# A change to a kernel

A Trainium2 kernel in raw Bass. Each change is traced through the code before it is run; then its result is given, and at the end why.

## The inputs

From the reference program:

~~~python
D_MODEL = 1024
BATCH = 1
SEQ = 256
DEPTH = 1
GRID_W = 64
CTX_LEN = 256
A_HEADS = 8
A_HEAD_DIM = 64
D_A = A_HEADS * A_HEAD_DIM
LORA_W = 64
LORA_A = 64
LORA_G = 128
B_HEADS = 8
B_HEAD_DIM = 64
D_B = B_HEADS * B_HEAD_DIM
WIN_H = 8
WIN_W = 16
N_EXPERTS = 16
N_GROUPS = 4
EXPERTS_PER_GROUP = N_EXPERTS // N_GROUPS
TOP_K = 2
D_EXPERT = 512
RMS_EPS = 1e-6
GN_EPS = 64e-5
IN_SPLITS = (D_A, D_A, D_A, 2 * LORA_W, 2 * LORA_A, LORA_G, D_B, D_B, D_B, D_MODEL, D_MODEL)
IN_COLS = sum(IN_SPLITS)
IN_OFFSETS = tuple(int(o) for o in np.cumsum(IN_SPLITS)[:-1])
DEPTH_2 = 2
HEAD_DIM = 64
Q_BLOCK = 128
MIX_W = 256
N_BRANCH = 4
SB_HEADS = 4
NSA_HEADS = 4
NSA_GATES = 3
CMP_LEN = 32
CMP_STRIDE = 16
SEL_LEN = 64
SEL_TOPK = 16
WINDOW = 512
RET_HEADS = 4
RET_CHUNK = 128
GLA_HEADS = 4
GLA_DK = 32
GLA_DV = 64
GLA_LOWRANK = 16
GLA_TAU = 16.0
GLA_CHUNK = 64
PEER_HEADS = 8
N_KEYS = 128
N_EXPERTS_2 = N_KEYS * N_KEYS
PEER_TOPK = 16
PEER_QDIM = 256
PEER_BLOCK = 128
LN_EPS = 1e-5
def setup_inputs(seed=0):
    out = dict(first_inputs(seed))
    for name, value in second_inputs(seed + 1).items():
        if name != "x":
            out[name + "_2"] = value
    return out
def setup_inputs(seed=0):
    import zlib
    import numpy as np
    out = dict(_drawn_inputs(seed))
    spreads = {}
    factors = {'rw_w_lora_b': 4.612,
     'rw_k_a': 3.291,
     'rw_ln_g': 3.457,
     'rw_ln_b': 5.805,
     'na_q_g': 6.798,
     'na_k_g': 8.0,
     'na_rpb': 3.301,
     'nsa_cmp_pos_2': 5.32,
     'ret_gn_g_2': 26.851,
     'ret_gn_b_2': 25.591,
     'gla_w_alpha_2': 4.84,
     'gla_b_alpha_2': 8.0,
     'gla_norm_g_2': 24.931,
     'nsa_cmp_wk_2': 3.187}
    for name, (base, spread) in spreads.items():
        noise = np.random.default_rng([zlib.crc32(name.encode()), seed]).standard_normal(out[name].shape)
        drawn = base * np.exp(spread * noise) if base else spread * noise
        out[name] = jnp.asarray(drawn.astype(out[name].dtype))
    for name, factor in factors.items():
        out[name] = (out[name] * factor).astype(out[name].dtype)
    return out
~~~

## The kernel

This version passes the check below. Parts that the changes do not touch are left out, as marked.

~~~python
from contextlib import ExitStack
import numpy as np
import concourse.bass as bass
from concourse import mybir
F32 = mybir.dt.float32
F32R = mybir.dt.float32r
U32 = mybir.dt.uint32
I32 = mybir.dt.int32
ALU = mybir.AluOpType
ACT = mybir.ActivationFunctionType
AX = mybir.AxisListType.X
P = 128
D = 1024
# ... lines 14 to 23 left out
PAIRS = NH // 2
CH = 64
# ... lines 26 to 32 left out
class Stage:
    def __init__(self, nc, name):
        self.nc, self.name, self.sems, self.count = nc, name, {}, {}
    def __getitem__(self, what):
        if what not in self.sems:
            self.sems[what] = self.nc.alloc_semaphore(f"{self.name}_{what}")
            self.count[what] = 0
        return self.sems[what]
    def wait(self, eng, what, n):
        if n > 0:
            eng.wait_ge(self[what], n)
    def link(self, eng, ins, what):
        ins.then_inc(self[what], 1)
        self.count[what] += 1
        eng.wait_ge(self[what], self.count[what])
    def close(self, C):
        C.past += list(self.sems.values())
class Core:
    def __init__(self, nc, ctx):
        self.nc, self.ctx, self.past = nc, ctx, []
        self.bank = [ctx.enter_context(nc.psum_tensor(f"bank{i}", [P, 512], F32)) for i in range(8)]
# ... lines 54 to 58 left out
    def keep(self, name, shape, dt=F32):
        return self.ctx.enter_context(self.nc.sbuf_tensor(name, shape, dt))
def constants_square():
# ... lines 62 to 64 left out
    out["ident"] = (i == j)
# ... lines 66 to 89 left out
def product(pe, out, terms):
    for n, (lhsT, rhs) in enumerate(terms):
        ins = pe.matmul(out, lhsT, rhs, start=(n == 0), stop=(n == len(terms) - 1))
# ... lines 93 to 101 left out
    for src, high, low in pairs:
        act.activation(high, src, ACT.Copy).then_inc(S["acts_high"], 1)
def split_low(S, dve, pairs):
    for n, (src, high, low) in enumerate(pairs):
# ... lines 106 to 109 left out
def linear(C, name, tiles, jobs, kt=KT, extra=None, ahead=(), lead=None, head=None, ring=RING, beside=None, few=None, scales=None, rates=None):
    nc = C.nc
    S = Stage(nc, name)
    by = []
    for j, job in enumerate(jobs):
        by.append("v" if job[9] is not None or (job[8] is None and j % 2) else "a")
    upto = {e: [sum(b == e for b in by[:j + 1]) for j in range(len(jobs))] for e in "av"}
    last = {job[0]: j + 1 for j, job in enumerate(jobs)}
    of_tile = [[j for j, job in enumerate(jobs) if job[0] == n] for n in range(len(tiles))]
# ... lines 119 to 125 left out
    before = [max((i for i in range(j) if home[i] == home[j]), default=None) for j in range(len(jobs))]
# ... lines 127 to 134 left out
    def where(j):
        _, _, cols, turned, _, _, n, _, _, _ = jobs[j]
        return C.bank[home[j]][0:cols if turned else n, 0:n if turned else cols]
    with ExitStack() as local:
        w2 = local.enter_context(nc.sbuf_tensor(name + "_halves", [P, 2, 2, TILE], F32R)) if any(halves) else None
        with nc.Block() as block:
            @block.sync
            def _(sp):
                head[0](S, sp)
                for n, src in enumerate(tiles):
# ... lines 145 to 161 left out
            def _(pe):
                def term(j, k):
                    tile, c0, cols, turned, acts, t0, n, _, _, _ = jobs[j]
                    w = [w2[:, nth[tile] % 2, i, :].rearrange("p (k c) -> p k c", k=kt)[:, k, c0:c0 + cols]
                         for i in range(2)]
                    x = [acts[i][:, k, t0:t0 + n] for i in range(2)]
                    a, b = (w, x) if turned else (x, w)
# ... lines 169 to 213 left out
            def _(dve):
                def low(i):
                    n = split_at[i]
                    for q, c in enumerate(COLUMNS):
# ... lines 218 to 255 left out
def opening(C, A, consts, mod, M, g1, gc, xT, xc, xn, T):
# ... lines 257 to 261 left out
    def loads(S, sp):
        for dst, src in ((M["cond"][:, :, :], A["cond"]), (M["bias"][:, :], A["mod_b"])):
            sp.dma_start(dst, src).then_inc(S["small"], 16)
        sp.dma_start(xc[:, :, :], A["ctxT"]).then_inc(S["x"], 16)
        for dst, src in early:
            sp.dma_start(dst, src).then_inc(S["x"], 16)
        for n, t in enumerate(order):
# ... lines 269 to 271 left out
    def sums(S, pe):
# ... lines 273 to 280 left out
        def turn(n):
# ... lines 282 to 286 left out
            ins.then_inc(S["turned"], 1)
# ... lines 288 to 319 left out
    def gains(S, dve):
# ... lines 321 to 323 left out
        dve.tensor_tensor(T["pair"], C.sq["ident"][:, 0:2], C.sq["ident"][:, 64:66], ALU.add).then_inc(S["pair"], 1)
# ... lines 325 to 334 left out
        for i, at in enumerate((MOD_FIRST, 0)):
            dve.wait_ge(S["turned"], HALF * (i + 1))
# ... lines 337 to 352 left out
def head_scales(C, Z, Q, kk, held, root, jobs, masks, biases):
    bank = C.bank
# ... lines 355 to 367 left out
    def sums(S, pe, tile, emptied):
        for g, group in enumerate(GROUPS):
# ... lines 370 to 392 left out
    def squares(S, act, tile, filled):
        for g, group in enumerate(GROUPS):
            if tile == SUMS_AT[g] - 1:
                for n in group:
# ... lines 397 to 401 left out
                    elif n < 6:
# ... lines 403 to 411 left out
    def scaled(S, dve, tile):
# ... lines 413 to 419 left out
        for g, group in enumerate(GROUPS):
# ... lines 421 to 423 left out
            for n in group:
# ... lines 425 to 432 left out
                elif n < 6:
# ... lines 434 to 451 left out
def first_rates(C, Z, F, loras, kk, jobs):
    half = lambda i: slice(CH * i, CH * i + CH)
    tok = lambda d: slice(P * d, P * d + P)
    def loads(S, sp):
        sp.wait_ge(S["low"], RATES_AT)
        for dst, src in loras:
            sp.dma_start(dst, src).then_inc(S["lora"], 16)
    def products(S, pe, tile, filled):
        def project(d):
            r = half(d)
            product(pe, C.bank[3][:, :], [(Z["lw"][r, tok(d)], F["wb"][r, :]), (C.sq["ones"][r, :], F["w0"][r, :])])\
                .then_inc(S["first_wl"], 1)
        def rates(d):
            r = half(d)
            for p in range(PAIRS):
                ins = pe.matmul(C.bank[6 + d][:, p * P:(p + 1) * P], F["ab"][r, p * P:(p + 1) * P], Z["la"][r, tok(d)],
# ... lines 468 to 496 left out
    def blends(S, dve, tile, filled):
# ... lines 498 to 503 left out
        for d in range(2):
# ... lines 505 to 508 left out
            dve.tensor_tensor(F["bb"][:, d, :, :], F["a"][:, d, :, :], kk[:, :, tok(d)], ALU.mult)
            dve.wait_ge(S["first_rate"], d + 1)
            dve.tensor_tensor(F["kn"][:, d, :, :], F["kn"][:, d, :, :], Z["k"][:, :, tok(d)], ALU.mult)
# ... lines 512 to 514 left out
        ins = pe.matmul(C.bank[d][:, p * P:(p + 1) * P], F["sig"][:, d, p * P:(p + 1) * P], C.sq[SIDES[d] + "_in"],
                        start=True, stop=True)
    ins.then_inc(S["logs"], 1)
def first_decays(C, S, act, F, d):
    act.wait_ge(S["logs"], d + 1)
    for dst, scale in ((F["ein"], 1.0), (F["eneg"], -1.0)):
        act.activation(dst[:, d, :, :].rearrange("p a c -> p (a c)"), C.bank[d][:, :], ACT.Exp, scale=scale)\
           .then_inc(S["decays"], 1)
def first_queries(S, dve, F, kk, d):
    parts = lambda a: a.rearrange("p a (c t) -> p a c t", c=2)
    query, key, grown = parts(F["qr"][:, d, :, 0:P]), parts(kk[:, :, P * d:P * d + P]), parts(F["ein"][:, d, :, :])
# ... lines 526 to 531 left out
    dve.tensor_tensor(F["kn"][:, d, :, :], F["kn"][:, d, :, :], F["eneg"][:, d, :, :], ALU.mult)
def first_keys(S, pool, F, d):
    pool.wait_ge(S["decays"], 2 * d + 2)
    pool.tensor_tensor(F["bb"][:, d, :, :], F["bb"][:, d, :, :], F["eneg"][:, d, :, :], ALU.mult)
def delta(C, Z, W, B):
    nc = C.nc
    STEPS = 4
    stages = [Stage(nc, f"delta{n}") for n in range(STEPS)]
    UN = 2 * NH
    SQ = 5
    CC = 2
    bank = C.bank
    def tile(n, d):
        return (1, 0, 3, 2)[n] if d else n
    def tok(n, d):
# ... lines 547 to 549 left out
    def half(i):
        return slice(CH * i, CH * i + CH)
    def cols(h):
        return slice(HD * h, HD * h + HD)
    def units(a, d):
        return a[:, d * NH:(d + 1) * NH]
    F = W["first"]
    qr, btok, ktok = F["qr"], B["btok"], B["ktok"]
    bb, kn = [F["bb"]] + 3 * [B["bb"]], [F["kn"]] + 3 * [B["kn"]]
    ein, eneg, tmp = F["ein"], F["eneg"], B["tmp"]
    X, MP, RQ, NT, FT, HB, ZT, SH = B["X"], B["MP"], B["RQ"], B["NT"], B["FT"], B["HB"], B["ZT"], B["SH"]
    V, yT = Z["v"], W["y"]
    groups = [(d, p) for d in range(2) for p in range(PAIRS)]
    NG = len(groups)
    quads = ((0, 0), (1, 1), (0, 1), (1, 0))
    def unit(d, p, i, c):
        return d * NH + 2 * p + (i ^ c)
    xbank = lambda d, q, j: bank[(2, 3, 0, 1)[2 * q + j]]
    mbank = lambda d, j: bank[6 - 2 * d + j]
    rbank = lambda s, b: bank[b % 4 if s < 3 else b]
    batch = lambda b: slice(2 * groups[b - b % 2][1] + groups[b][0] * NH + b % 2,
# ... lines 571 to 578 stand in the diff
        @block.tensor
        def _(pe):
            def project(n):
                S = stages[n]
                for d in range(2):
                    r = half(d)
                    pe.wait_ge(stages[n - 1]["masked"], 2)
                    product(pe, bank[6 + d][:, :], [(Z["lw"][r, tok(n, d)], W["wb"][r, :]),
                                                    (C.sq["ones"][r, :], W["w0"][r, :])]).then_inc(S["wl"], 1)
            def rates(n):
                S = stages[n]
                for d in range(2):
                    r = half(d)
                    pe.wait_ge(stages[n - 1]["masked"], 4)
                    for p in range(PAIRS):
                        ins = product(pe, bank[4 + d][:, p * P:(p + 1) * P],
                                      [(W["ab"][r, p * P:(p + 1) * P], Z["la"][r, tok(n, d)])])
                    ins.then_inc(S["al"], 1)
            def logs(n):
                S = stages[n]
                for d, side in enumerate(SIDES):
                    pe.wait_ge(S["sig"], d + 1)
                    pe.wait_ge(stages[n - 1]["tok"], 4)
                    pe.wait_ge(stages[n - 1]["tok_q"], 2)
# ... lines 603 to 606 left out
            for step in range(STEPS):
                S = stages[step]
                latent = step >= 2
                last = step + 1 == STEPS
                for d in range(2):
                    if step:
                        pe.wait_ge(S["operands"], d + 1)
                    if step and d:
# ... lines 615 to 628 stand in the diff
                                    at = (p % 2) * 256 + n * 128
                                    out = xbank(d, q, i ^ c)[half(c), at:at + 128]
                                    query = qr[half(i), d, p, :].rearrange("p (a c t) -> p a c t", a=2, c=CC)[:, :, c, :]
                                    if latent:
                                        pe.matmul(out.rearrange("p (a t) -> p a t", a=2), src[half(i), d, p, half(c)],
# ... lines 634 to 637 left out
                            for i, c in quads:
                                ins = pe.matmul(mbank(d, i ^ c)[half(c), p * CH:(p + 1) * CH], qr[half(i), d, p, half(c)],
# ... lines 640 to 643 left out
                def products():
                    for d in range(2):
                        if not last:
                            pe.wait_ge(stages[step + 1]["sig"], d + 1)
                        for p in range(PAIRS):
                            for i, c in quads:
                                u = unit(d, p, i, c)
                                ins = pe.matmul(bank[6 + d][half(c), cols(u % NH)], X[half(c), u, 2, :],
# ... lines 652 to 668 stand in the diff
                        pe.wait_ge(S["power"], s * NG + b + 1)
                    pe.wait_ge(S["summed"], s * NG + b + 1)
                def emptied(s, b):
                    if s < 3 and b >= 4:
                        taken(s, b - 4)
                    elif s in (1, 2) or s == 3 and b < 4:
                        taken(s - 1, b + 4)
                    elif s == 3:
                        pe.wait_ge(S["tok"], 4)
                        pe.wait_ge(S["tok_q"], 2)
                        pe.wait_ge(S["w_out"], 2)
                        if not last:
                            pe.wait_ge(stages[step + 1]["decays"], 4)
                def square_round(s, k):
                    powers = ([(1, 0, 0)] if s < SQ else []) + ([(0, 1, 1)] if s < SQ - 1 else []) + \
                             ([(2, 3, 2)] if s else [])
                    for q in range(2):
                        for left, right, at in powers:
                            for i in range(2):
                                u = groups[2 * k + q][0] * NH + 2 * groups[2 * k + q][1] + i
                                out = rbank(s, 2 * k + i)[:, q * 192 + at * CH:q * 192 + (at + 1) * CH]
                                for c in range(CC):
                                    h, to = half(lies(i, s, c)), half(lies(i, min(s + 1, SQ), c))
                                    part = lambda n: X[h, u, 0, :] if s == 0 and n == 1 else MP[h, u, n, :]
                                    ins = pe.matmul(out[to], part(left), part(right), start=True, stop=True)
                    ins.then_inc(S["round"], 1)
                for s in range(SQ + 1):
# ... lines 696 to 707 left out
                    elif s == 1:
                        turn_tokens()
                    elif s == 2 and not last:
                        logs(step + 1)
                for b in range(4):
                    d = b // 2
                    pe.wait_ge(S["tok"], 2 * d + 2)
                    pe.wait_ge(S["tok_q"], d + 1)
                    pe.wait_ge(S["w_out"], d + 1)
                    pe.wait_ge(S["summed"], SQ * NG + b + 1)
                    pe.wait_ge(S["power"], SQ * NG + b + 1)
                    for u in range(4 * b, 4 * b + 4):
                        for c in range(CC):
                            ins = pe.matmul(bank[b][half(c), (u % 4) * P:(u % 4) * P + P], MP[half(c), u, 3, :],
                                            RQ[half(c), u, :], start=True, stop=True)
                    ins.then_inc(S["solved"], 1)
                if not last:
                    pe.wait_ge(stages[step + 1]["decays"], 4)
                for d in range(2):
# ... lines 727 to 752 stand in the diff
                        elif step:
                            pe.wait_ge(stages[step - 1]["state"], 3 + d)
                        else:
                            pe.wait_ge(S["zero"], 1)
                        c = chunk(i, d)
                        for p in range(PAIRS):
                            for j in range(2):
                                ins = pe.matmul(bank[d][half(j), p * CH:(p + 1) * CH], FT[half(j), c, d, p, :],
                                                SH[half(j), now(step, i), d, p, :], start=True, stop=True)
                        ins.then_inc(S["advanced"], 1)
                advance(0)
                if latent:
                    for d in range(2):
# ... lines 766 to 772 stand in the diff
                if latent:
                    for d in range(2):
# ... lines 775 to 788 stand in the diff
                            for c in range(CC):
                                for i in range(2):
                                    ins = pe.matmul(bank[4 + d][half(i), p * P + c * CH:p * P + c * CH + CH],
                                                    SH[half(i), now(step, chunk(c, d)), d, p, :], ZT[half(i), d, p, half(c)],
                                                    start=True, stop=True)
                        ins.then_inc(S["y_state"], 1)
                if last:
                    pe.wait_ge(S["state"], 4)
                    for p in range(PAIRS):
                        for t in range(TT):
                            pe.transpose(bank[p // 2][:, (p % 2) * SEQ + t * P:(p % 2) * SEQ + (t + 1) * P],
                                         V[:, TT + t, p * P:(p + 1) * P], C.sq["ident"])
# ... lines 801 to 804 left out
        def _(pool):
            def whole(d):
                return ein[:, d, :, CH - 1 if d == 0 else 0:P:CH]
            for step in range(STEPS):
# ... lines 809 to 812 left out
                for d in range(2):
                    for c in range(CC):
                        pool.tensor_tensor(FT[:, c, d, :, :], C.masks[:, 4, :].unsqueeze(1).broadcast_to([P, PAIRS, CH]),
                                           whole(d)[:, :, c:c + 1].broadcast_to([P, PAIRS, CH]), ALU.mult)\
                            .then_inc(S["whole"], 1)
                if step + 1 < STEPS:
                    after = stages[step + 1]
                    pool.wait_ge(S["tails"], 4)
                    for d in range(2):
                        pool.wait_ge(after["rate"], PAIRS * (d + 1))
                        pool.tensor_tensor(B["kn"][:, d, :, :], tmp[:, d, :, :], Z["k"][:, :, tok(step + 1, d)], ALU.mult)\
                            .then_inc(after["kdir"], 1)
                        pool.tensor_tensor(B["bb"][:, d, :, :], W["a"][:, d, :, :], W["kk"][:, :, tok(step + 1, d)], ALU.mult)\
# ... lines 826 to 831 left out
                pool.tensor_copy(ZT[:, :, :, :], qr[:, :, :, P:2 * P]).then_inc(S["queries"], 1)
        @block.scalar
        def _(act):
# ... lines 835 to 849 left out
            def decays(n):
                S = stages[n]
                for d in range(2):
                    act.wait_ge(S["logs"], d + 1)
                    act.wait_ge(stages[n - 1]["whole"], 4)
                    for dst, scale in ((ein, 1.0), (eneg, -1.0)):
                        act.activation(dst[:, d, :, :].rearrange("p a c -> p (a c)"), bank[4 + d][:, :], ACT.Exp,
                                       scale=scale).then_inc(S["decays"], 1)
            for step in range(STEPS):
# ... lines 859 to 863 left out
                for s in range(SQ):
                    to, of = (slice(0, 2), slice(0, 2)) if s < SQ - 1 else (slice(3, 4), slice(2, 3))
                    for b in range(NG):
# ... lines 867 to 869 left out
                        act.activation(MP[:, batch(b), to, :], rbank(s, b)[:, 0:384]
                                       .rearrange("p (u a t) -> p u a t", u=2, a=3)[:, :, of, :], ACT.Copy)\
                           .then_inc(S["power"], 1)
                    if s == 2 and not last:
                        decays(step + 1)
                    if s == 0 and not last:
                        gains(step + 1)
                    if s == 1:
# ... lines 878 to 884 stand in the diff
                    act.activation(MP[:, batch(b), 3, :], rbank(SQ, b)[:, 0:384]
                                   .rearrange("p (u a t) -> p u a t", u=2, a=3)[:, :, 2, :], ACT.Copy).then_inc(S["power"], 1)
                for b in range(4):
                    act.wait_ge(S["solved"], b + 1)
                    act.activation(NT[:, 4 * b:4 * b + 4, :], bank[b][:, :].rearrange("p (u t) -> p u t", u=4), ACT.Copy,
                                   scale=-1.0).then_inc(S["nt"], 1)
                act.wait_ge(S["added"], 1)
# ... lines 892 to 906 stand in the diff
            def blend(n, d):
# ... lines 908 to 914 stand in the diff
            def operands(n, d):
                S = stages[n]
                parts = lambda a: a.rearrange("p a (c t) -> p a c t", c=CC)
                query, key, grown = parts(qr[:, d, :, 0:P]), parts(W["kk"][:, :, tok(n, d)]), parts(ein[:, d, :, :])
# ... lines 919 to 921 left out
                dve.wait_ge(stages[n - 1]["turned"], 6)
# ... lines 923 to 925 left out
                if n >= 2:
                    if n > 2:
                        dve.wait_ge(stages[n - 1]["queries"], 1)
                    dve.tensor_tensor(qr[:, d, :, P:2 * P], Z["r"][:, :, lat(n, d)], ein[:, d, :, :], ALU.mult)\
# ... lines 930 to 932 left out
                dve.tensor_tensor(kn[n][:, d, :, :], kn[n][:, d, :, :], eneg[:, d, :, :], ALU.mult).then_inc(S["k"], 1)
# ... lines 934 to 937 left out
                S.link(dve, dve.tensor_tensor(bb[n][:, d, :, :], bb[n][:, d, :, :], eneg[:, d, :, :], ALU.mult), "operands")
            dve.memset(SH[:, 0, :, :, :], 0.0).then_inc(stages[0]["zero"], 1)
            for step in range(STEPS):
# ... lines 941 to 945 left out
                def tails(d):
                    decay = whole(d).unsqueeze(3).broadcast_to([P, PAIRS, CC, CH])
                    parts = lambda a: a[:, d, :, :].rearrange("p a (c t) -> p a c t", c=CC)
                    dve.tensor_tensor(parts(tmp), parts(bb[step]), decay, ALU.mult).then_inc(S["tails"], 1)
                    dve.tensor_tensor(parts(eneg), parts(kn[step]), decay, ALU.mult).then_inc(S["tails"], 1)
                w = 2 if latent else 1
                for d in range(2):
# ... lines 953 to 961 left out
                    for j in range(2):
                        dve.tensor_tensor(units(MP, d)[:, j::2, 0, :],
# ... lines 964 to 968 left out
                    dve.tensor_tensor(units(MP, d)[:, :, 3, :], C.masks[:, 4, :].unsqueeze(1).broadcast_to([P, NH, CH]),
                                      units(X, d)[:, :, 0, :], ALU.subtract).then_inc(S["start"], 1)
                def advance_sums(s, b):
# ... lines 972 to 974 left out
                    of = rbank(s, b)[:, 0:384].rearrange("p (u a t) -> p u a t", u=2, a=3)
                    if s == SQ:
                        ins = dve.tensor_copy(MP[:, batch(b), 3, :], of[:, :, 2, :])
                    elif s in (0, SQ - 1):
                        ins = dve.tensor_tensor(MP[:, batch(b), 2, :], of[:, :, 0, :],
                                                C.masks[:, 4, :].unsqueeze(1).broadcast_to([P, 2, CH]), ALU.add)
                    else:
                        ins = dve.tensor_tensor(MP[:, batch(b), 2:4, :], of[:, :, 0:3:2, :],
                                                C.masks[:, 4:6, :].unsqueeze(1).broadcast_to([P, 2, 2, CH]), ALU.add)
                    ins.then_inc(S["summed"], 1)
                def query_out(d):
# ... lines 986 to 995 stand in the diff
                for d in range(2):
                    tails(d)
                if not step:
                    dve.wait_ge(S["tails"], 4)
                for d in range(2):
                    dve.wait_ge(S["w"], d + 1)
                    dve.tensor_copy(units(RQ, d)[:, :, CH:2 * CH], bank[6 + d][:, :].rearrange("p (h t) -> p h t", h=NH))\
                       .then_inc(S["w_out"], 1)
# ... lines 1004 to 1016 left out
                    for d in range(2):
                        operands(step + 1, d)
                dve.wait_ge(S["factor"], 1)
                dve.wait_ge(S["whole"], 4)
# ... lines 1021 to 1034 stand in the diff
                state(0)
# ... lines 1036 to 1049 stand in the diff
                                          bank[4 + d][:, :].rearrange("p (a t) -> p a t", a=PAIRS), ALU.add)\
                           .then_inc(S["y"], 1)
                    dve.wait_ge(S["y"], 2)
        @block.gpsimd
        def _(pool):
# ... lines 1055 to 1062 left out
def close(C, A, Z, y, ya, yb, gates, xT, mod, g2, h2, rw, router):
    nc = C.nc
    S = Stage(nc, "close")
    bank = C.bank
# ... lines 1067 to 1070 left out
    rk, vT, sq = Z["q"], Z["kb"][:, 0:2, :], Z["kb"][:, 2:4, :]
    vT2 = vT.rearrange("p a (b c) -> p (a b) c", b=2)
    with ExitStack() as local:
# ... lines 1074 to 1081 left out
        with nc.Block() as block:
            @block.sync
            def _(sp):
# ... lines 1085 to 1089 left out
                for n in range(4):
                    if n >= 2:
                        sp.wait_ge(S["pair"], 2 * (n - 1))
                    sp.dma_start(out_tile(n), A["w_out"][n]).then_inc(S[f"out{n}"], 16)
# ... lines 1094 to 1288 left out
def na_attention(C, A, Z, Q, qn, kn, yb, weights, F, kk):
    nc = C.nc
    S = Stage(nc, "na")
    N = NH * TT
    M = N // 2
    units = [na_unit(n) for n in range(N)]
    part = lambda n: slice(HD * (n % 2), HD * (n % 2) + HD)
    cut = lambda k: slice(k * P, (k + 1) * P)
    with ExitStack() as local:
# ... lines 1298 to 1305 left out
        with nc.Block() as block:
            @block.sync
            def _(sp):
                for n in range(OWN, N):
                    sp.wait_ge(S["biased"], n - OWN + 1)
                    sp.dma_start(na_bias(Q, n)[:, CTX:ALL], A["na_bias"][units[n]]).then_inc(S[f"bias{n % 4}"], 16)
# ... lines 1312 to 1315 left out
            def _(pool):
                for n in range(OWN, N):
                    bias = na_bias(Q, n)[:, CTX:ALL]
                    pool.wait_ge(S[f"bias{n % 4}"], 16)
                    pool.tensor_tensor(bias, bias, mask[:, units[n][1], :], ALU.add).then_inc(S["bias_masked"], 1)
# ... lines 1321 to 1323 left out
            def _(pe):
                def scores(m):
                    if m >= 2:
                        pe.wait_ge(S["biased"], 2 * m - 2)
                    for n in (2 * m, 2 * m + 1):
                        h, t = units[n]
# ... lines 1330 to 1332 left out
                def turn(m):
                    S.wait(pe, "turned_out", 2 * m)
                    for n in (2 * m, 2 * m + 1):
                        pe.wait_ge(S["normed"], n + 1)
                        for k in range(4):
                            ins = pe.transpose(C.bank[4 + n % 2][:, cut(k)], sc[:, n % HELD, cut(k)], C.sq["ident"])
                        ins.then_inc(S["turned"], 1)
                def mix(m):
                    pe.wait_ge(S["turned_out"], 2 * m + 2)
                    S.wait(pe, "out", m - 1)
                    for k in range(4):
                        for n in (2 * m, 2 * m + 1):
                            h = units[n][0]
# ... lines 1346 to 1362 left out
            def _(act):
# ... lines 1364 to 1370 left out
                for m in range(M):
# ... lines 1372 to 1374 left out
                    for n in (2 * m, 2 * m + 1):
                        act.wait_ge(S["turned"], n + 1)
# ... lines 1377 to 1380 left out
            def _(dve):
                def begin(m):
                    dve.wait_ge(S["scores"], m + 1)
                    S.wait(dve, "turned", 2 * m - 6)
# ... lines 1385 to 1394 left out
                def take(m):
                    h, t = units[2 * m]
# ... lines 1397 to 1418 left out
def moe(C, A, h2, rw, rb, xT, mod):
    nc = C.nc
    S = Stage(nc, "moe")
# ... lines 1422 to 1442 left out
    with ExitStack() as local:
# ... lines 1444 to 1456 left out
        at = sb("r_at", [P, TT])
# ... lines 1458 to 1467 left out
        tok = sb("h2_tokens", [P, TT, 2, D], F32R)
# ... lines 1469 to 1486 left out
        with nc.Block() as block:
            @block.sync
            def _(sp):
                for n, (kind, e) in enumerate(seq):
# ... lines 1491 to 1501 left out
            def _(pool):
# ... lines 1503 to 1510 left out
                for n, (kind, e) in enumerate(seq):
# ... lines 1512 to 1520 left out
            def _(pe):
                def misc(m):
                    pe.wait_ge(S["misc_out"], m + 1)
                    if m < 4:
                        for i in range(2):
                            k = 2 * m + i
                            for h in range(2):
                                for t in range(TT):
                                    ins = pe.matmul(misc_bank[:, (2 * i + h) * P:(2 * i + h + 1) * P],
                                                    tok[:, t, h, k * P:(k + 1) * P], hot[:, t, 4 * P:5 * P],
                                                    start=(t == 0), stop=(t == TT - 1))
                    else:
                        for s in range(2 * (m - 4), min(2 * (m - 4) + 2, SLOTS)):
                            for t in range(TT):
                                i = 2 * (s % 2) + t
                                ins = pe.transpose(misc_bank[:, i * P:(i + 1) * P],
                                                   hot[:, t, s * P:(s + 1) * P].bitcast(F32), C.sq["ident"])
                    ins.then_inc(S["misc"], 1)
                def turn_hidden(e):
# ... lines 1540 to 1542 left out
                    for m in range(HT):
                        ins = pe.transpose(turn_bank[:, m * P:(m + 1) * P], hidden[:, m * P:(m + 1) * P], C.sq["ident"])
                    ins.then_inc(S["turned"], 1)
# ... lines 1546 to 1557 left out
                for t in range(TT):
                    for c in range(2):
                        for k in range(4):
                            ins = pe.transpose(sums(t, c)[:, k * P:(k + 1) * P], h2[:, 4 * c + k, t * P:(t + 1) * P],
                                               C.sq["ident"])
# ... lines 1563 to 1666 left out
            def _(act):
# ... lines 1668 to 1685 left out
                def after(n):
# ... lines 1687 to 1694 left out
                    if (kind == U0 and e) or (kind == U3 and e == PASSES - 1):
                        who = e - 1 if kind == U0 else e
                        act.wait_ge(S["turned"], who + 1)
# ... lines 1698 to 1744 left out
            def _(dve):
# ... lines 1746 to 1769 left out
                def hide(n, e):
                    dve.wait_ge(S["piece"], 2 * n + 2)
                    dve.wait_ge(S["silu"], e + 1)
                    if e:
                        dve.wait_ge(S["turned"], e)
# ... lines 1775 to 1802 left out
                for i in range(4):
                    c = slice((i % 2) * 512, (i % 2) * 512 + 512)
                    dve.wait_ge(S["tok_high"], i + 1)
                    dve.tensor_tensor(tok[:, i // 2, 1, c], sums(i // 2, i % 2)[:, :],
                                      tok[:, i // 2, 0, c].bitcast(F32), ALU.subtract).then_inc(S["tok_low"], 1)
# ... lines 1808 to 1873 left out
                    dve.tensor_scalar(hidden[:, t * P:(t + 1) * P], C.sq["ident"], den[:, t:t + 1], None, ALU.mult)\
# ... lines 1875 to 1883 left out
def first_block(C, A, xT, consts):
    nc = C.nc
    with ExitStack() as outer:
# ... lines 1887 to 1899 left out
        with ExitStack() as mid:
# ... lines 1901 to 1910 left out
            F = {"wb": C.ring[:, 2, 0:NH * HD], "ab": C.ring[:, 2, NH * HD:2 * NH * HD],
# ... lines 1912 to 1916 left out
            with ExitStack() as local:
# ... lines 1918 to 1923 left out
                turns = local.enter_context(nc.sbuf_tensor("mod_pair", [P, 2], F32))
# ... lines 1925 to 1941 left out
                def lead_low(S, dve):
                    tmp = Z["v"]
# ... lines 1944 to 1984 left out
                def turned(col, n, dst, lo, func=None):
# ... lines 1986 to 2022 left out
            with ExitStack() as local:
                sl = lambda name, shape: local.enter_context(nc.sbuf_tensor(name, shape, F32))
                W = {"kk": kk, "a": sl("w_a", [P, 2, PAIRS, P]), "sig": sl("w_sig", [P, 2, NH * HD]),
# ... lines 2026 to 2035 left out
                with ExitStack() as inner:
# ... lines 2037 to 2039 left out
                    B = {"btok": si("b_btok", [P, 2, NH * HD]), "ktok": si("b_ktok", [P, 2, NH * HD]),
# ... lines 2041 to 2058 left out
TOPK = 16
# ... lines 2060 to 2067 left out
def mixers(C, A, l_, v2, V, xT, mg, o, spare):
    nc = C.nc
    S = Stage(nc, f"mix{l_}")
# ... lines 2071 to 2077 left out
    units = [(t, h) for t in range(TT) for h in range(H4)]
    N = len(units)
# ... lines 2080 to 2086 left out
    bank = C.bank
# ... lines 2088 to 2091 left out
    half = lambda i: slice(CH * i, CH * i + CH)
    with ExitStack() as local:
        sb = lambda name, shape, dt=F32: local.enter_context(nc.sbuf_tensor(f"x_{name}_{l_}", shape, dt))
        Z = {n: sb(n, [P, 2, SEQ]) for n in ("sq", "sk", "sv", "rq", "rk", "rv", "rg", "gv", "gr", "nq", "nk", "nvx")}
# ... lines 2096 to 2155 left out
        with nc.Block() as block:
# ... lines 2157 to 2188 left out
            def _(pe):
# ... lines 2190 to 2363 left out
                def turn(n):
# ... lines 2365 to 2369 left out
                    ins.then_inc(S["turned"], 1)
                def mix(n):
# ... lines 2372 to 2375 left out
                    side_by_side([bank[7][rows(h), q * SEQ + t * P:q * SEQ + (t + 1) * P] for h in range(2)],
                                 [[(vc[:, :], pcT[:, i * P:(i + 1) * P])] +
                                  [(Z["nvx"][:, k % 2, (k // 2) * HD:(k // 2 + 1) * HD], pT[:, i % 2, a * P:(a + 1) * P])
                                   for a, k in enumerate(key_tiles(t))] for i in (n - 1, n)]).then_inc(S["mixed"], 2)
# ... lines 2380 to 2412 left out
            def _(act):
# ... lines 2414 to 2526 left out
                def turned_out(n):
                    act.wait_ge(S["turned"], n + 1)
# ... lines 2529 to 2564 left out
            def _(dve):
# ... lines 2566 to 2708 left out
                def begin(n):
                    dve.wait_ge(S["scores"], n + 1)
                    if n >= 2:
                        dve.wait_ge(S["turned"], n - 1)
# ... lines 2713 to 2761 left out
def merge_peer(C, A, l_, V, x1, mg, o, zh, spare, E, out):
    nc = C.nc
    S = Stage(nc, f"peer{l_}")
    NB = 4
    PAIR = KT // 2
    bank = C.bank
    U = TT * PH
# ... lines 2769 to 2791 left out
    with ExitStack() as local:
# ... lines 2793 to 2818 left out
        index = sb("peer_index", [P, U, TOPK], U32)
# ... lines 2820 to 2831 left out
        use = [place[:j + 1].count(place[j]) for j in range(ROWS)]
# ... lines 2833 to 2843 left out
        qbank = lambda n: bank[6 + n % 2][:, 0:P]
        sbank = lambda n: bank[4 + n % 2][:, 0:SEQ]
        tbank = lambda k: bank[4 + k // 4][:, (k % 4) * P:(k % 4) * P + P]
        with nc.Block() as block:
# ... lines 2848 to 2903 left out
            def _(pe):
# ... lines 2905 to 2916 left out
                def turn_normed(t):
                    for k in range(KT):
# ... lines 2919 to 2923 left out
                        if k % 4 == 3:
                            ins.then_inc(S["turned"], 1)
# ... lines 2926 to 3039 left out
            def _(act):
# ... lines 3041 to 3058 left out
                def channels(t):
                    act.wait_ge(S["turned"], 2 * t + 1)
# ... lines 3061 to 3073 left out
                def query_out(j, t):
                    n = JOB_AT[j, t]
                    act.wait_ge(S["job"], n + 1)
                    act.activation(qv[t][:, j, :], qbank(n), ACT.Copy).then_inc(S["q_out"], 1)
# ... lines 3078 to 3102 left out
                act.activation(alpha[:, :], C.sq["ident"], ACT.Copy, scale=DN_ALPHA).then_inc(S["alpha"], 1)
# ... lines 3104 to 3163 left out
            def _(dve):
# ... lines 3165 to 3201 left out
                def channels(t):
                    dve.wait_ge(S["turned"], 2 * t + 2)
# ... lines 3204 to 3206 left out
                def best_eight():
# ... lines 3208 to 3244 left out
                    dve.tensor_scalar(index[:, 0, a], pf[:, 0, a], offset, None, ALU.add).then_inc(S["found"], 1)
# ... lines 3246 to 3262 left out
                def next_eight():
# ... lines 3264 to 3292 left out
                    dve.tensor_scalar(index[:, 0, b], pf[:, 0, b], offset, None, ALU.add).then_inc(S["found"], 1)
                def search(g, piece):
# ... lines 3295 to 3332 left out
                    if piece == 3:
# ... lines 3334 to 3351 left out
                        dve.tensor_scalar(index[:, g, :], pf[:, 0, :], offset, None, ALU.add).then_inc(S["found"], 1)
# ... lines 3353 to 3443 left out
def layer(C, A, l_, xT, E, out):
    nc = C.nc
    with ExitStack() as outer:
# ... lines 3447 to 3449 left out
        V = {name: v2[:, at:at + n] for name, (at, n) in VEC2_AT.items()}
# ... lines 3451 to 3468 left out
        C = Core(nc, ctx)
        square = C.keep("square", [P, len(SQUARE), P])
        C.sq = {k: square[:, i, :] for i, k in enumerate(SQUARE)}
        C.wide = square[:, 0:4, :].rearrange("p a c -> p (a c)")
        epst = C.keep("eps", [P, len(EPS)])
        C.eps = [epst[:, i:i + 1] for i in range(len(EPS))]
        C.masks = C.keep("masks", [P, 6, CH])
        vec = C.keep("vec", [P, VEC_COLS])
        C.v = {}
        for name, (at, n) in VEC_AT.items():
# ... lines 3479 to 3504 left out
def tiled(w, cols):
    K, N = w.shape
# ... lines 3507 to 3522 left out
def lay_out(I):
# ... lines 3524 to 3536 left out
    for name, (at, n) in VEC_AT.items():
# ... lines 3538 to 3585 left out
    tok = np.arange(SEQ)[:, None]
# ... lines 3587 to 3600 left out
    cols = lambda a, n: w[:, :, a:a + n]
# ... lines 3602 to 3622 left out
        for name, (at, n) in VEC2_AT.items():
# ... lines 3624 to 3639 left out
~~~

## The check

Each version is built for the chip and then run in the instruction-level simulator with its race detector on. The run must end, and the outputs must be finite and agree with the reference within bounds. A version can fail by a data race, a semaphore race, a deadlock, NaN or inf, wrong values, a read of memory that it has not written, or a refusal by the build. The simulator fills memory that was never written with NaN and refuses most reads of bytes that still belong to an earlier tile.

## Change 1, to the kernel above

~~~diff
--- before.py
+++ after.py
@@ -571,8 +571,9 @@
                             2 * groups[b - b % 2][1] + groups[b][0] * NH + b % 2 + 3, 2)
     def lies(i, s, c):
         return c ^ (i & (s - 1) & 1) if s else c
-    tbank = lambda t: bank[4 + t % 4]
-    turns = [(d, what) for d in range(2) for what in ("b", "k", "q")]
+    tbank = lambda what: bank[4 if what == "b" else 5]
+    qbank = lambda j: bank[6 + j][:, 0:256]
+    turns = [(0, "q"), (0, "b"), (0, "k"), (1, "b"), (1, "k"), (1, "q")]
     now = lambda n, i: (2 * n + i) % 3
     chunk = lambda i, d: i if d == 0 else 1 - i
     with nc.Block() as block:
@@ -615,14 +616,14 @@
                         if latent and step > 2:
                             pe.wait_ge(stages[step - 1]["y"], 2)
                         else:
-                            pe.wait_ge(stages[step - 1]["hb"], 8)
+                            pe.wait_ge(stages[step - 1]["hb"], 4)
                     for q in range(2):
                         if d:
                             pe.wait_ge(S["x"], 2 * q + 2)
                         elif step and q:
                             pe.wait_ge(stages[step - 1]["state"], 4)
                         elif step > 2:
-                            pe.wait_ge(stages[step - 1]["y_own_out"], 8)
+                            pe.wait_ge(stages[step - 1]["y_own_out"], 4)
                         for p in range(2 * q, 2 * q + 2):
                             for n, src in enumerate((bb[step], kn[step])):
                                 for i, c in quads:
@@ -652,17 +653,22 @@
                                                 V[half(c), tile(step, d), cols(2 * p + i)], start=True, stop=True)
                         ins.then_inc(S["w"], 1)
                 def turn_tokens():
-                    for n, (d, what) in enumerate(turns):
+                    for d, what in turns:
                         pe.wait_ge(S["tails"], 2 * d + 2)
-                        if n >= 4:
-                            pe.wait_ge(S["tok"], n - 3)
-                        elif n >= 2:
-                            pe.wait_ge(S["w_out"], n - 1)
+                        if what == "q":
+                            pe.wait_ge(S["tok_q"] if d else S["w_out"], 1 if d else 2)
+                        elif d:
+                            pe.wait_ge(S["tok"], 1 if what == "b" else 2)
                         elif not last:
-                            pe.wait_ge(stages[step + 1]["a"], n + 1)
+                            pe.wait_ge(stages[step + 1]["a"], 1 if what == "b" else 2)
                         for p in range(PAIRS):
-                            src = {"b": tmp[:, d, p, :], "k": eneg[:, d, p, :], "q": qr[:, d, p, 0:P]}[what]
-                            ins = pe.transpose(tbank(n)[:, p * P:(p + 1) * P], src, C.sq["ident"])
+                            if what == "q":
+                                for i, c in quads:
+                                    ins = pe.matmul(qbank(i ^ c)[half(c), p * CH:(p + 1) * CH], qr[half(i), d, p, half(c)],
+                                                    C.sq["ident"][half(i), half(i)], start=True, stop=True)
+                            else:
+                                src = {"b": tmp, "k": eneg}[what][:, d, p, :]
+                                ins = pe.transpose(tbank(what)[:, p * P:(p + 1) * P], src, C.sq["ident"])
                         ins.then_inc(S["turned"], 1)
                 def taken(s, b):
                     if s < SQ:
@@ -727,26 +733,26 @@
                     for p in range(PAIRS):
                         for i, c in quads:
                             h, at = 2 * p + i, (d * PAIRS + p) * CH
-                            pe.matmul(bank[4 + (i ^ c)][half(i), at:at + CH], ktok[half(c), d, cols(h)],
+                            pe.matmul(bank[4 + c][half(i), at:at + CH], ktok[half(c), d, cols(h)],
                                       V[half(c), tile(step, d), cols(h)], start=d == p == 0, stop=False, skip_group_check=True)
                 pe.wait_ge(S["nt"], 4)
                 for d in range(2):
                     for p in range(PAIRS):
                         for i, c in quads:
                             at = (d * PAIRS + p) * CH
-                            ins = pe.matmul(bank[6 + (i ^ c)][half(i), at:at + CH], NT[half(c), unit(d, p, i, c), 0:CH],
+                            ins = pe.matmul(bank[6 + c][half(i), at:at + CH], NT[half(c), unit(d, p, i, c), 0:CH],
                                             btok[half(c), d, cols(2 * p + i)], start=True, stop=True)
                 ins.then_inc(S["factor"], 1)
                 for d in range(2):
                     for p in range(PAIRS):
                         for i, c in quads:
                             h, at = 2 * p + i, (d * PAIRS + p) * CH
-                            ins = pe.matmul(bank[4 + (i ^ c)][half(i), at:at + CH], btok[half(c), d, cols(h)],
+                            ins = pe.matmul(bank[4 + c][half(i), at:at + CH], btok[half(c), d, cols(h)],
                                             NT[half(c), unit(d, p, i, c), CH:2 * CH], start=False, stop=True,
                                             skip_group_check=True)
                 ins.then_inc(S["added"], 1)
                 def advance(i):
-                    pe.wait_ge(S["ft"], 4 * i + 4)
+                    pe.wait_ge(S["ft"], 2 * i + 2)
                     for d in range(2):
                         if i:
                             pe.wait_ge(S["state"], d + 1)
@@ -766,7 +772,7 @@
                         for p in range(PAIRS):
                             for i, c in quads:
                                 at = (d * PAIRS + p) * CH
-                                ins = pe.matmul(bank[2 + (i ^ c)][half(i), at:at + CH], NT[half(c), unit(d, p, i, c), 0:CH],
+                                ins = pe.matmul(bank[2 + c][half(i), at:at + CH], NT[half(c), unit(d, p, i, c), 0:CH],
                                                 X[half(c), unit(d, p, i, c), 1, :], start=True, stop=True)
                     ins.then_inc(S["z"], 1)
                 advance(1)
@@ -775,14 +781,14 @@
                         for p in range(PAIRS):
                             for i, c in quads:
                                 u, at = unit(d, p, i, c), (d * PAIRS + p) * CH
-                                out = bank[6 + (i ^ c)][half(i), at:at + CH]
+                                out = bank[6 + c][half(i), at:at + CH]
                                 pe.matmul(out, V[half(c), tile(step, d), cols(2 * p + i)], X[half(c), u, 3, :], start=True,
                                           stop=False, skip_group_check=True)
                                 ins = pe.matmul(out, NT[half(c), u, CH:2 * CH], X[half(c), u, 1, :], start=False, stop=True,
                                                 skip_group_check=True)
                     ins.then_inc(S["y_own"], 1)
-                    pe.wait_ge(S["zt"], 4)
-                    pe.wait_ge(S["hb"], 8)
+                    pe.wait_ge(S["zt"], 2)
+                    pe.wait_ge(S["hb"], 4)
                     for d in range(2):
                         pe.wait_ge(S["state"], d + 1)
                         for p in range(PAIRS):
@@ -878,7 +884,7 @@
                         for n, (d, what) in enumerate(turns):
                             if what != "q":
                                 act.wait_ge(S["turned"], n + 1)
-                                act.activation((btok if what == "b" else ktok)[:, d, :], tbank(n)[:, :], ACT.Copy)\
+                                act.activation((btok if what == "b" else ktok)[:, d, :], tbank(what)[:, :], ACT.Copy)\
                                    .then_inc(S["tok"], 1)
                 for b in range(1, NG, 2):
                     act.wait_ge(S["round"], SQ * (NG // 2) + b // 2 + 1)
@@ -892,15 +898,13 @@
                 for i in range(2):
                     for d in range(2):
                         c, of = chunk(i, d), slice(d * 256, (d + 1) * 256)
-                        for h in range(2):
-                            act.activation(HB[half(h), c, of], bank[4 + (h ^ c)][half(h), of], ACT.Copy).then_inc(S["hb"], 1)
+                        act.activation(HB[:, c, of], bank[4 + c][:, of], ACT.Copy).then_inc(S["hb"], 1)
                 if latent:
                     act.wait_ge(S["y_own"], 1)
-                    for i, c in quads:
+                    for c in range(CC):
                         for d in range(2):
                             at = lat(step, d).start + CH * c
-                            act.activation(yT[half(i), d, :, at:at + CH],
-                                           bank[6 + (i ^ c)][half(i), d * 256:(d + 1) * 256]
+                            act.activation(yT[:, d, :, at:at + CH], bank[6 + c][:, d * 256:(d + 1) * 256]
                                            .rearrange("p (a t) -> p a t", a=PAIRS), ACT.Copy).then_inc(S["y_own_out"], 1)
         @block.vector
         def _(dve):
@@ -908,7 +912,7 @@
                 S = stages[n]
                 a = W["a"][:, d, :, :]
                 dve.wait_ge(S["a"], d + 1)
-                dve.wait_ge(stages[n - 1]["turned"], 3 * d + 1)
+                dve.wait_ge(stages[n - 1]["turned"], turns.index((d, "b")) + 1)
                 for p in range(PAIRS):
                     dve.tensor_scalar(tmp[:, d, p, :], a[:, p, :], C.v["k_a"][:, p:p + 1],
                                       C.v["one_minus_k_a"][:, p:p + 1], ALU.mult, ALU.add).then_inc(S["rate"], 1)
@@ -986,10 +990,7 @@
                     n = turns.index((d, "q"))
                     dve.wait_ge(S["turned"], n + 1)
                     for j in range(2):
-                        to = units(RQ, d)[:, :, 0:CH].rearrange("p (a j) t -> p a j t", j=2)[:, :, j, :]
-                        of = tbank(n)[:, :].rearrange("p (a i c) -> p a i c", a=PAIRS, i=2)
-                        dve.tensor_copy(to[half(0)], of[half(0), :, j, :])
-                        ins = dve.tensor_copy(to[half(1)], of[half(1), :, 1 - j, :])
+                        ins = dve.tensor_copy(units(RQ, d)[:, j::2, 0:CH], qbank(j).rearrange("p (a t) -> p a t", a=PAIRS))
                     ins.then_inc(S["tok_q"], 1)
                 for b in range(NG):
                     advance_sums(0, b ^ 1)
@@ -1021,14 +1022,12 @@
                 for i in range(2):
                     for d in range(2):
                         c = chunk(i, d)
-                        for h in range(2):
-                            f = FT[half(h), c, d, :, :].rearrange("p a t -> p (a t)")
-                            dve.tensor_tensor(f, f, bank[6 + (h ^ c)][half(h), d * 256:(d + 1) * 256], ALU.add)\
-                               .then_inc(S["ft"], 1)
+                        f = FT[:, c, d, :, :].rearrange("p a t -> p (a t)")
+                        dve.tensor_tensor(f, f, bank[6 + c][:, d * 256:(d + 1) * 256], ALU.add).then_inc(S["ft"], 1)
                 def state(i):
                     for d in range(2):
                         c = chunk(i, d)
-                        dve.wait_ge(S["hb"], 4 * i + 4)
+                        dve.wait_ge(S["hb"], 2 * i + 2)
                         dve.wait_ge(S["advanced"], 2 * i + d + 1)
                         dve.tensor_tensor(SH[:, now(step, i + 1), d, :, :].rearrange("p a t -> p (a t)"), bank[d][:, 0:256],
                                           HB[:, c, d * 256:(d + 1) * 256], ALU.add).then_inc(S["state"], 1)
@@ -1036,14 +1035,13 @@
                 if latent:
                     dve.wait_ge(S["z"], 1)
                     dve.wait_ge(S["queries"], 1)
-                    for i, c in quads:
-                        dve.tensor_tensor(ZT[half(i), :, :, half(c)], ZT[half(i), :, :, half(c)],
-                                          bank[2 + (i ^ c)][half(i), :].rearrange("p (d a t) -> p d a t", d=2, a=PAIRS),
+                    for c in range(CC):
+                        dve.tensor_tensor(ZT[:, :, :, half(c)], ZT[:, :, :, half(c)], bank[2 + c][:, :].rearrange("p (d a t) -> p d a t", d=2, a=PAIRS),
                                           ALU.add).then_inc(S["zt"], 1)
                 state(1)
                 dve.wait_ge(S["state"], 4)
                 if latent:
-                    dve.wait_ge(S["y_own_out"], 8)
+                    dve.wait_ge(S["y_own_out"], 4)
                     for d in range(2):
                         dve.wait_ge(S["y_state"], d + 1)
                         dve.tensor_tensor(yT[:, d, :, lat(step, d)], yT[:, d, :, lat(step, d)],
~~~

### Trace

1. Hunks in order.
- Helpers: `tbank` is now keyed by `what` (bank 4 for "b", 5 for "k"). `qbank(j)` is new (banks 6 and 7, columns 0:256). `turns` becomes (0,q),(0,b),(0,k),(1,b),(1,k),(1,q).
- PE step start: `hb` 8→4, `y_own_out` 8→4.
- `turn_tokens`: new waits, and q becomes four 64-wide matmuls per pair against `ident`.
- Factor, added, z and y_own outputs: bank base+(i^c)→base+c. `ft` wait 4i+4→2i+2, `zt` 4→2, `hb` 8→4.
- ACT: token copy uses `tbank(what)`. HB and yT copies merge both halves.
- DVE: `blend` index, `query_out` copies, merged FT and ZT additions, `hb` 2i+2, `y_own_out` 4.

2. Numbering of `turned`. One increment per entry gives (0,q)=1, (0,b)=2, (0,k)=3, (1,b)=4, (1,k)=5, (1,q)=6. ACT enumerates the same list and skips q, so it waits 2, 3, 4, 5 and increments `tok` to 1..4 for (0,b),(0,k),(1,b),(1,k). `query_out` uses `turns.index((d,"q"))+1`: 1 and 6. `blend` uses 2 and 4. The old `3*d+1` would have named the wrong entries; the new expression names the reader of `tmp[d]`.

3. Are banks 4 and 5 free at each turn? (0,b) writes bank 4 after `a`>=1, and rates put d=0 in `bank[4 + d]`, so a count of 1 frees bank 4. (0,k) on bank 5 waits `a`>=2. (1,b) reuses bank 4 after `tok`>=1, which is ACT's copy of (0,b). (1,k) reuses bank 5 after `tok`>=2, the copy of (0,k).
On the last step no `a` wait exists. Banks 4 and 5 then hold `mbank(1, j)`. The turn waits on `tails`, and those DVE instructions are traced after the printed per-d loop that makes the masked operands. The exact reading lines are left out. These two banks carried d=0's b and k, first, before the change too.

4. Are banks 6 and 7 free for q? `products` writes `bank[6 + d]`, and DVE reads both and increments `w_out`. (0,q) writes both banks, so it needs both reads done: the wait is `w_out`>=2. (1,q) waits `tok_q`>=1, set by the last of `query_out(0)`'s two copies. The next users are rounds with s>=3, b=6,7; `emptied` there waits `tok` 4, `tok_q` 2 and `w_out` 2. `logs` on banks 4 and 5 also waits `tok` 4. Rounds with s<3 stay on banks 0..3. No collision is found.

5. Does the new `tok_q` wait make a cycle? PE at (1,q) waits for `query_out(0)`, which needs only `turned`>=1, already issued. DVE's earlier printed work (sums for s=0, tails, `w_out`) needs nothing behind the turn. If blends come first, they need `turned` 2 and 4, which depend only on ACT's `tok`. A cycle would need DVE to run `advance_sums(2, ...)` before `query_out(0)`, since PE issues round 2 after `turn_tokens`. The call sites stand in lines 1004 to 1016, left out. No printed line shows that order, so this remains a residual risk.

6. Is the q product the same data? For (i,c) the stationary operand is `qr[half(i), d, p, half(c)]` (K=64 channels, M=64 tokens) and the moving one is `ident[half(i), half(i)]`, a 64×64 identity block. The output is token by channel of head 2p+i, at partitions half(c), columns p*64, bank 6+(i^c).
DVE copies `qbank(j)` to `units(RQ, d)[:, j::2, 0:CH]`. At half(c), j=i^c, slot 2p+j is exactly `unit(d,p,i,c)`. Sample: c=1, j=0 gives i=1, head 2p+1, slot 2p. The old copy took `1 - j` on half(1): the same head. Shapes are [128,4,64] on both sides. The stationary and moving operands share start partition 64i; the output starts at 64c, so the tile positions are legal.

7. Row tiles in one bank for q: (0,0) and (1,1) share bank 6 from different row tiles but in different quadrants. The Trainium skill's PSUM page quotes the vendor forbidding different row tiles in one bank at the same time, while its measured error is for one bank × quadrant. The score products `mbank(d, i ^ c)[half(c), ...]` from `qr[half(i), d, p, half(c)]` have the same placement, so the check's simulator already accepts this form. Every q matmul has `start=True` and none accumulates, so clearing bits harms nothing.

8. Outputs moved to bank base+c. The operands sit at half(c), so row tile c now always writes bank base+c, and i selects the quadrants. Different row tiles no longer share a bank.
In bank 4+c, `start=d == p == 0` fires once per (i,c), clearing that bank on half(i). Later pairs find clear bits and overwrite; the "added" pass finds set bits and adds. The PSUM page's zero-region rule (bank × written quadrants) supports this: i=0 and i=1 clear different quadrants. Bank 6 outputs between them do not touch banks 4 and 5.
In y_own each V matmul is immediately followed by its accumulating NT matmul, so no clear falls between them.

9. Readers of those banks. HB: `HB[:, c, of]` from `bank[4 + c][:, of]`; offset (d*4+p)*64 spans d*256..d*256+255, equal to `of`. FT from `bank[6 + c]` uses the same columns. ZT takes `bank[2 + c][:, :]` as [2,4,64] into `ZT[:, :, :, half(c)]`, also [128,2,4,64]. yT takes bank 6+c to `at = lat(step, d).start + CH * c`. Each maps (i,c) as the writer does. Each DVE addition keeps only one PSUM input.

10. Counts. `hb`: 2×2=4 increments, in i-major order, so state(0) waits 2 and state(1) waits 4, covering both d. PE waits 4. `ft`: 4 increments; `advance(0)` waits 2, `advance(1)` waits 4. `zt`: 2, waited as 2. `y_own_out`: 2×2=4, waited as 4 by DVE and by the next step's PE. No printed wait keeps an old maximum.

11. Reuse afterwards. y_own writes banks 6 and 7 after `advance(1)` waited `ft` 4, so FT's reads are done. y_state writes `bank[4 + d]` after `hb` 4. It also follows `zt` 2, so the next step's x banks 2 and 3 are free. The next step's banks 6 and 7 wait `y_own_out` 4; after a non-latent step, PE has already passed `ft` 4.

12. Overwrites of sources. `blend` writes `tmp[d]` after its own b turn (2 or 4). `operands` writes `qr` and waits `turned` 6, the last entry, which is (1,q). `decays` writes `eneg` after `logs`, issued behind all turns on PE, where matmuls complete in order. RQ's previous reader (`solved`) precedes the turns on PE.

13. Weighing. Banks, counts and layouts all close on printed lines. The riskiest new access is (1,q) into banks 6 and 7, closed by `pe.wait_ge(S["tok_q"] if d else S["w_out"], 1 if d else 2)`. What remains is the unseen position of `query_out`, which could only make a deadlock. The forecast is a pass.

Verdict before the run: it passes the check (chance of passing: 85 in 100).

### Result

The version passed the check. It also gave the right result on a Trainium2 chip.

## Why change 1 passed

A near version failed with a data race:

~~~text
PsumBankConflict: PSUM bank conflict (core 0): PE WRITE(bank6) and the earlier DVE READ(bank6) both use PSUM bank 6, partitions 0-31, and nothing orders them: the earlier instruction is DVE instruction #317 and engine PE is only synchronized with DVE instructions through #315.
Prior Instruction I-7466 : DVE TensorCopy wait:S[delta0_turned]>=3 out=[dt.float32@ring_set+4096:[[12288, 128], [256, 4], [1, 64]]] in=[dt.float32@bank6_set:[[512, 128], [1, 256]]] 
[cut]
~~~

From that version to this one:

~~~diff
--- before.py
+++ after.py
@@ -573,6 +573,6 @@
         return c ^ (i & (s - 1) & 1) if s else c
     tbank = lambda what: bank[4 if what == "b" else 5]
-    qbank = lambda d, j: bank[6 + j][:, d * 256:(d + 1) * 256]
-    turns = [(d, what) for d in range(2) for what in ("b", "k", "q")]
+    qbank = lambda j: bank[6 + j][:, 0:256]
+    turns = [(0, "q"), (0, "b"), (0, "k"), (1, "b"), (1, "k"), (1, "q")]
     now = lambda n, i: (2 * n + i) % 3
     chunk = lambda i, d: i if d == 0 else 1 - i
@@ -657,5 +657,5 @@
                         pe.wait_ge(S["tails"], 2 * d + 2)
                         if what == "q":
-                            pe.wait_ge(S["w_out"], 2)
+                            pe.wait_ge(S["tok_q"] if d else S["w_out"], 1 if d else 2)
                         elif d:
                             pe.wait_ge(S["tok"], 1 if what == "b" else 2)
@@ -665,5 +665,5 @@
                             if what == "q":
                                 for i, c in quads:
-                                    ins = pe.matmul(qbank(d, i ^ c)[half(c), p * CH:(p + 1) * CH], qr[half(i), d, p, half(c)],
+                                    ins = pe.matmul(qbank(i ^ c)[half(c), p * CH:(p + 1) * CH], qr[half(i), d, p, half(c)],
                                                     C.sq["ident"][half(i), half(i)], start=True, stop=True)
                             else:
@@ -913,5 +913,5 @@
                 a = W["a"][:, d, :, :]
                 dve.wait_ge(S["a"], d + 1)
-                dve.wait_ge(stages[n - 1]["turned"], 3 * d + 1)
+                dve.wait_ge(stages[n - 1]["turned"], turns.index((d, "b")) + 1)
                 for p in range(PAIRS):
                     dve.tensor_scalar(tmp[:, d, p, :], a[:, p, :], C.v["k_a"][:, p:p + 1],
@@ -991,5 +991,5 @@
                     dve.wait_ge(S["turned"], n + 1)
                     for j in range(2):
-                        ins = dve.tensor_copy(units(RQ, d)[:, j::2, 0:CH], qbank(d, j).rearrange("p (a t) -> p a t", a=PAIRS))
+                        ins = dve.tensor_copy(units(RQ, d)[:, j::2, 0:CH], qbank(j).rearrange("p (a t) -> p a t", a=PAIRS))
                     ins.then_inc(S["tok_q"], 1)
                 for b in range(NG):
~~~

The easiest place to break is the second query turn, which writes banks 6 and 7 while DVE may still be copying out the first. In `turns` the two entries are (0,"q") and (1,"q"), and both use `qbank(j)`, which is `bank[6 + j][:, 0:256]`. PE holds (1,"q") with `pe.wait_ge(S["tok_q"] if d else S["w_out"], 1 if d else 2)`. The second `tensor_copy` of `query_out(0)` sets `tok_q` to 1, so both banks have been read by then.

The near version gave each d its own columns, `d * 256:(d + 1) * 256`, and, besides `tails`, waited only `S["w_out"]`, 2. That count covers the earlier `bank[6 + d]` copies, not `query_out(0)`. The message shows this read: a DVE TensorCopy waiting `delta0_turned` >= 3, the place of (0,"q") in the old order, taking 256 columns of bank 6 from its start. The PE instruction is not printed; the (1,"q") matmul is the likely one.

Separate columns did not help. The PSUM page's rule, which the message applies, is that two engines on one bank and 32-partition quadrant must be ordered, whatever the address.

The merged halves hold too: row tile c writes bank base+c, with counts 4, 4, 2 and 4 for `hb`, `ft`, `zt` and `y_own_out`.

The trace in hindsight. The forecast was right. Step 4 decided it: "(1,q) waits `tok_q`>=1, set by the last of `query_out(0)`'s two copies", and step 13 named that line as the one to trust.

Step 2 is false in part: "The old `3*d+1` would have named the wrong entries". For d=0 it gives 1, now (0,q), which is wrong; for d=1 it gives 4, which is still (1,b). Only one entry would have been wrong. Step 5 is inexact where it says that `turned` 2 and 4 "depend only on ACT's `tok`": the printed waits before `turned` 2 are `tails`, `w_out` and `a`, and only (1,b) adds `tok`; the conclusion stands, since none of these waits on `query_out(0)`.

Step 5 rested on left-out lines for where `query_out` is called, and step 3 on left-out lines for the readers of banks 4 and 5 on the last step. The pass settles both for this run: no deadlock and no conflict there. The chip gave the right result as well.

To carry over. When transposes or products of two directions are packed into the same PSUM banks and another engine reads the first without waiting for the second, check that the second write waits for that read, even if the columns differ, because the conflict is counted per bank and quadrant.
